# A change to a kernel

A Trainium2 kernel in raw Bass. Each change is traced through the code before it is run; then its result is given, and at the end why.

## The inputs

From the reference program:

~~~python
D_MODEL = 1024
BATCH = 1
SEQ = 256
DEPTH = 1
CHUNK = 64
Q_BLOCK = 128
EPS = 1e-6
DIFF_HEADS = 8
DIFF_DH = 64
DIFF_W = DIFF_HEADS * 2 * DIFF_DH
CH_HEADS = 8
CH_DH = 64
CH_W = CH_HEADS * CH_DH
CH_LEFT = 8
REL_CLIP = 128
PEER_HEADS = 8
PEER_NKEYS = 128
PEER_NEXP = PEER_NKEYS * PEER_NKEYS
PEER_DKEY = 128
PEER_TOPK = 16
PEER_BLOCK = 128
IN_SIZES = (DIFF_W, DIFF_W, DIFF_W, CH_W, CH_W, CH_W, D_MODEL, D_MODEL)
IN_COLS = sum(IN_SIZES)
IN_SPLITS = tuple(int(s) for s in np.cumsum(IN_SIZES)[:-1])
D_MIX = D_MODEL
D_LRU = D_MIX // 2
LRU_BLOCKS = 8
LRU_BLOCK = D_LRU // LRU_BLOCKS
CONV_WIDTH = 4
LRU_C = 8.0
N_HEADS = 8
N_KV_HEADS = 2
GQA_GROUP = N_HEADS // N_KV_HEADS
HEAD_DIM = (D_MIX - D_LRU) // N_HEADS
D_ATTN = N_HEADS * HEAD_DIM
WINDOW = 128
BLOCK_Q = 128
D_FF = 2816
RMS_EPS = 1e-6
D_IN = 2 * D_LRU + (N_HEADS + 2 * N_KV_HEADS) * HEAD_DIM
MASK_VALUE = -1e30
_drawn_inputs = setup_inputs
def setup_inputs(seed=0):
    out = dict(first_inputs(seed))
    for name, value in second_inputs(seed + 1).items():
        if name != "x":
            out[name + "_2"] = value
    return out
def setup_inputs(seed=0):
    import zlib
    import numpy as np
    out = dict(_drawn_inputs(seed))
    spreads = {}
    factors = {'b_gate': 8.0,
     'diff_lk1': 2.829,
     'diff_lq2': 2.92,
     'diff_subln_w': 4.194,
     'chunk_rel_bias': 5.658,
     'norm2_w': 8.0,
     'peer_wq': 2.976,
     'peer_keys': 2.977,
     'peer_u': 3.327,
     'peer_v': 2.956,
     'conv_b_2': 3.366,
     'b_rg_2': 42.749,
     'b_ig_2': 22.072,
     'sinks_2': 2.871,
     'ffn2_post_g_2': 3.737}
    for name, (base, spread) in spreads.items():
        noise = np.random.default_rng([zlib.crc32(name.encode()), seed]).standard_normal(out[name].shape)
        drawn = base * np.exp(spread * noise) if base else spread * noise
        out[name] = __import__('jax').numpy.asarray(drawn.astype(out[name].dtype))
    for name, factor in factors.items():
        out[name] = (out[name] * factor).astype(out[name].dtype)
    return out
~~~

## The kernel

This version passes the check below. Parts that the changes do not touch are left out, as marked.

~~~python
import numpy as np
import concourse.bass as bass
import concourse.mybir as mybir
from contextlib import ExitStack
F32 = mybir.dt.float32
F32R = mybir.dt.float32r
BF16 = mybir.dt.bfloat16
I32 = mybir.dt.int32
U32 = mybir.dt.uint32
ALU = mybir.AluOpType
ACT = mybir.ActivationFunctionType
AX = mybir.AxisListType
P = 128
T = 256
TT = T // P
D = 1024
KD = D // P
EPS = 1e-6
HEADS = 8
SUB = 64
PEER_H, NKEY, TOPK = 8, 128, 16
# ... lines 22 to 29 left out
RING = 4
AHEAD = RING - 1
_sizes = [("qk", 12), ("vd", 4), ("vc", 2), ("gate", 8), ("bd", 4), ("bc", 2), ("out", 4),
          ("wq", 4), ("pu", 64), ("pv", 64), ("gu1", 22), ("dn1", 11), ("in2", 7), ("wo", 4),
          ("gu2", 22), ("dn2", 11)]
CH = {}
NCH = 0
for _name, _n in _sizes:
    CH[_name] = NCH
# ... lines 39 to 41 left out
           ("in2", 7), ("gu2", 22)]
UN = {}
_n0 = 0
# ... lines 45 to 50 stand in the diff
GROUPS = T // GT
NORMS = ["norm1_w", "norm2_w", "final_norm_w", "ffn1_pre_g_2", "ffn1_post_g_2", "mix_pre_g_2",
         "g_attn", "mix_post_g_2", "ffn2_pre_g_2", "ffn2_post_g_2"]
def build_program(nc, A, out):
    ctx = ExitStack()
    with ctx:
        def sem(name):
            return ctx.enter_context(nc.semaphore(name))
        def sb(name, shape, dt=F32, at=ctx):
            return at.enter_context(nc.sbuf_tensor(name, shape, dt))
# ... lines 61 to 63 left out
        resid = sb("resid", [P, TT, D])
        xh = sb("xh", [P, KD, T], F32R)
        xl = sb("xl", [P, KD, T], F32R)
        wb = sb("wb", [P, 2, D])
# ... lines 68 to 78 left out
        ssq = sb("ssq", [P, TT])
        var = sb("var", [P, TT])
        nw_i = sb("nw_i", [P, TT], I32)
        nw_a = sb("nw_a", [P, TT])
        nw_b = sb("nw_b", [P, TT])
        rstd = sb("rstd", [P, TT])
        st = ExitStack()
        y = sb("y", [P, TT, D], at=st)
        junk = sb("junk", [P, D], at=st)
# ... lines 88 to 148 left out
        y_again = sb("y_again", [P, TT, D], at=st)
        junk_again = sb("junk_again", [P, D], at=st)
# ... lines 151 to 173 left out
        o2 = sb("o2", [P, TT, 4, P], at=st1)
# ... lines 175 to 189 left out
        hidden = nc.dram_tensor("hidden", (NKEY // 2, P, 2 * T), F32, kind="Internal").ap()
        acc = ctx.enter_context(nc.psum_tensor("acc", [P, 4, 512], F32))
        ub = ctx.enter_context(nc.psum_tensor("ub", [P, 2, 512], F32))
        mb = ctx.enter_context(nc.psum_tensor("mb", [P, 2, 512], F32))
# ... lines 194 to 196 left out
        c_done = sem("c_done")
        u_free = sem("u_free")
        c_read = sem("c_read")
        t_in = sem("t_in")
        t_ps = sem("t_ps")
        t_high = sem("t_high")
        t_low = sem("t_low")
        wb_in = [sem(f"wb_in{k}") for k in range(2)]
# ... lines 205 to 210 stand in the diff
        rb_ok = sem("rb_ok")
        keys_in = sem("keys_in")
        keys_go = sem("keys_go")
# ... lines 214 to 238 left out
        spill = [sem(f"spill{k}") for k in range(4)]
        fetch = [sem(f"fetch{k}") for k in range(4)]
        pool_go = sem("pool_go")
# ... lines 242 to 246 left out
        hd_g = sem("hd_g")
        hd_m = sem("hd_m")
        a_h = sem("a_h")
        a_l = sem("a_l")
# ... lines 251 to 262 left out
        la_e = sem("la_e")
        m2_ok = sem("m2_ok")
        mu_ok = sem("mu_ok")
# ... lines 266 to 272 stand in the diff
            return range(2 * j, 2 * j + 2)
        block = ctx.enter_context(nc.Block())
# ... lines 275 to 280 stand in the diff
                sp.wait_ge(w_low, c - RAW + 1)
                sp.dma_start(raw[:, slot, :],
                             stream[bass.ds(c, 1)].rearrange("a p n -> p (a n)")).then_inc(raw_in[slot], 16)
            pairs = (NCH - RAW) // 2
            with sp.Fori(0, pairs) as i:
                for j in range(2):
# ... lines 287 to 298 stand in the diff
                a = A[NORMS[n]]
                w = a.shape[1]
                pool.dma_start(wb[:, n % 2, 0:w], a.to_broadcast([P, w])).then_inc(wb_in[n % 2], 16)
# ... lines 302 to 311 left out
            pool.dma_start(lq[:, :, :], A["lq"].to_broadcast([P, 4 * SUB])
                           .rearrange("p (a b) -> p a b", a=4)).then_inc(par1, 16)
            pool.dma_start(subw[:, :], A["subln"].to_broadcast([P, P])).then_inc(par1, 16)
            pool.dma_start(bgate[:, :], A["b_gate"]).then_inc(par1, 16)
            pool.dma_start(rb[:, :, :], A["rel"]).then_inc(rb_in, 16)
# ... lines 317 to 328 left out
            pool.dma_start(keysT[:, :, :], A["keys"]).then_inc(keys_in, 16)
            pool.tensor_copy(iota8[:, :, :], iota[:, :, None].to_broadcast([P, NKEY, GT])
                             ).then_inc(iota_ok, 1)
            def store(n, k):
                pool.wait_ge(hd_g, n + 1)
# ... lines 334 to 358 stand in the diff
                n = i * 4 + (16 * q + j)
                if not (isinstance(n, int) and n + 4 >= 64):
                    load(n + 4, j)
                if isinstance(n, int):
                    if n + 2 < 64:
                        if (n + 2) % 16 == 0:
                            pool.wait_ge(g_sb, GROUPS * ((n + 2) // 16 + 1))
                        mp = (n + 2) % 32
                        gated(n + 2, (j + 2) % 4, slice(2 * mp, 2 * mp + 2))
# ... lines 368 to 374 stand in the diff
                    value_step(q, 3, j)
            for n in range(3, 6):
# ... lines 377 to 382 left out
            pool.dma_start(cols[:, :, :], A["cols"]).then_inc(par2, 16)
            pool.dma_start(sinkb[:, :, :], A["sinks"].to_broadcast([P, 8])
                           .rearrange("p (a b) -> p a b", a=4)).then_inc(par2, 16)
            pool.wait_ge(pool_c, 2 + 2)
            for g, name in enumerate(("w_rg", "w_ig")):
                for r in range(2):
                    pool.dma_start(bd[SUB * r:SUB * r + SUB, g, :, SUB * r:SUB * r + SUB],
                                   A[name][r]).then_inc(par2, 16)
# ... lines 391 to 398 left out
        def _(act):
            def split(c, slot):
                act.wait_ge(raw_in[slot % RAW], arrived(c, slot))
                if not isinstance(c, int) or c >= RING:
                    act.wait_ge(c_done, c - RING + 1)
                act.copy(wh[:, slot, :], raw[:, slot % RAW, :]).then_inc(w_high, 1)
            def arrived(c, slot):
                return ((c - slot % RAW) // RAW) * 16 + 16 if isinstance(c, int) else \
                    (c - slot % RAW) * (16 // RAW) + 16
            def ahead(c):
                if isinstance(c, int) and c + AHEAD < NCH:
                    split(c + AHEAD, (c + AHEAD) % RING)
            def ahead_at(c, cmod):
                split(c + AHEAD, (cmod + AHEAD) % RING)
            nt = [0]
            def transposed(dh, dl, tiles, to=0):
                for g in range(tiles // 2):
                    act.wait_ge(t_ps, nt[0] + 1)
                    act.copy(dh[:, to + 2 * g:to + 2 * g + 2, :],
                             acc[:, g, :].rearrange("p (a b) -> p a b", a=2)).then_inc(t_high, 1)
                    nt[0] += 1
            def read_acc(dst, stage, banks=4):
                act.wait_ge(c_done, CH[stage] + dict(_sizes)[stage])
                for b in range(banks):
# ... lines 423 to 431 stand in the diff
                act.copy(qkT[:, 2 * j:2 * j + 2, :],
                         ub[:, j % 2, :].rearrange("p (a b) -> p a b", a=2)).then_inc(u_free, 1)
            with act.Fori(1, 3) as i:
                for j in range(4):
                    ahead_at(i * 4 + j, j)
                    act.wait_ge(c_done, i * 4 + (j + 1))
                    act.copy(qkT[:, bass.ds(i * 8 + 2 * j, 2), :],
# ... lines 439 to 441 left out
            read_acc(vd, "vd")
            for c in range(CH["vc"], CH["vc"] + 2):
                ahead(c)
            read_acc(vc, "vc", banks=2)
            act.wait_ge(par1, 48)
            with act.Fori(0, 2) as i:
                for j in range(4):
                    ahead_at(i * 4 + (CH["gate"] + j), CH["gate"] + j)
                    act.wait_ge(c_done, i * 4 + (CH["gate"] + j + 1))
                    for k in range(2):
                        last = act.activation(gate[:, bass.ds(i * 8 + (2 * j + k), 1), :],
                                              ub[:, j % 2, k * T:k * T + T].rearrange("p (a b) -> p a b", a=1),
                                              ACT.Sigmoid, bias=bgate[:, bass.ds(i * 8 + (2 * j + k), 1)])
# ... lines 455 to 457 left out
            def attention(count, n0, sb_, pb_, pt_, mx_, r_, rr_, blocks_of, out_of, sink=False):
                def exps(n):
# ... lines 460 to 462 left out
                    for r in range(2):
                        act.activation(pb_[:, b, r, 0:nk], sb_[:, b, r, 0:nk], ACT.Exp,
                                       bias=mx_[:, b, r:r + 1], scale=-1.0,
                                       accum_out=r_[:, b, r:r + 1]).then_inc(at_ex, 1)
# ... lines 467 to 478 left out
                def output(n):
                    act.wait_ge(at_o, n0 + n + 1)
                    parts, dst = out_of(n)
                    w = P // parts
                    for r in range(parts):
                        last = act.activation(dst[:, r * w:r * w + w], mb[:, n % 2, r * w:r * w + w],
                                              ACT.Copy, scale=rr_[:, n % 4, r:r + 1])
# ... lines 486 to 497 left out
                      (2, oc[:, n % 2, (n - 16) // 2, :]))
            transposed(odh, odl, KD)
# ... lines 500 to 506 stand in the diff
                act.wait_ge(c_done, CH["wq"] + u + 1)
                act.copy(pqT[:, 2 * u:2 * u + 2, :],
                         ub[:, (UN["wq"] + u) % 2, :].rearrange("p (a b) -> p a b", a=2)).then_inc(u_free, 1)
            for n in range(4):
                tt, k = n // 2, n % 2
                act.wait_ge(sk_ps, n + 1)
                for s in range(2):
                    last = act.copy(sc12[:, tt, 4 * k:4 * k + 4, s, :],
                                    acc[:, 2 * k + s, :].rearrange("p (a b) -> p a b", a=4))
                last.then_inc(sk_sb, 1)
            CU, CV = CH["pu"], CH["pv"]
            def hidden_step(n, nmod):
                ahead_at(n + CU, CU + nmod)
                act.wait_ge(c_done, n + (CU + 1))
                if not isinstance(n, int) or n >= 4:
                    act.wait_ge(spill[nmod % 4], (n - nmod % 4) * 4)
                act.activation(hid[:, nmod % 4, :, :].rearrange("p a b -> p (a b)"), ub[:, nmod % 2, :],
                               ACT.Gelu).then_inc(hd_g, 1)
            for n in range(TOPK_U):
                hidden_step(n, n)
                for tt in range(TT):
# ... lines 528 to 530 left out
                    if n == min(16 * tt + 17, TOPK_U - 1):
                        act.wait_ge(ix_ps, tt + 1)
                        for k, dst in enumerate((i1T, i2T)):
                            act.copy(dst[:, tt * P:tt * P + P], mb[:, tt, k * P:k * P + P])
# ... lines 535 to 539 left out
            for q in range(2):
                with act.Fori(0, 4) as i:
                    for j in range(4):
                        hidden_step(i * 4 + (TOPK_U + 16 * q + j), j)
                        for g in range(2):
                            spread(i * 8 + (GROUPS * q + 2 * j + g), g,
                                   bass.ds(i * (8 * GT) + (2 * j + g) * GT, GT), q)
            def high_step(n, nmod):
                act.wait_ge(hd_m, n + 1)
                if not isinstance(n, int) or n >= 2:
                    act.wait_ge(c_done, n + (CV - 1))
                act.copy(ah[:, nmod % 2, :, :], hid[:, nmod % 4, :, :]).then_inc(a_h, 1)
            high_step(0, 0)
            def value_step(q, i, j):
                n = i * 4 + (16 * q + j)
                if not (isinstance(n, int) and n == 63):
                    high_step(n + 1, j + 1)
                ahead_at(n + CV, CV + j)
                if q in (1, 2):
                    for g in groups_at(i, j):
                        spread(i * 8 + (GROUPS * (q + 1) + g), g % 2,
                               bass.ds(i * (8 * GT) + g * GT, GT), (q + 1) % 2)
            for q in range(QG):
                if q in (1, 2):
                    act.wait_ge(hd_m, 16 * q)
                with act.Fori(0, 3) as i:
                    for j in range(4):
# ... lines 567 to 574 stand in the diff
                    ahead_at(c, cmod)
                    act.wait_ge(c_done, c + 1)
                    if not isinstance(n, int) or n >= 2:
                        act.wait_ge(f_f, n - 1)
                    act.activation(fs[:, b, :], ub[:, umod % 2, 0:T], ACT.Silu).then_inc(f_s, 1)
                for j in range(2):
                    hidden(C + j, C + j, U + j, U + j, nf + j, j % 2)
                with act.Fori(0, 5) as i:
                    for j in range(2, 6):
# ... lines 584 to 591 stand in the diff
                ahead(CH["in2"] + u)
                act.wait_ge(c_done, CH["in2"] + u + 1)
                b = (UN["in2"] + u) % 2
                src = ub[:, b, :].rearrange("p (a b) -> p a b", a=2)
                if u < 2:
                    act.copy(xin[:, 2 * u:2 * u + 2, CONV - 1:], src).then_inc(u_free, 1)
                elif u < 4:
                    act.activation(gl[:, 2 * u - 4:2 * u - 2, :], src, ACT.Gelu_apprx_tanh).then_inc(u_free, 1)
                elif u < 6:
                    act.copy(q2T[:, 2 * u - 8:2 * u - 6, :], src).then_inc(u_free, 1)
                else:
                    act.copy(q2T[:, 4, :], src[:, 0, :]).then_inc(u_free, 1)
# ... lines 604 to 608 left out
            for t in range(LT):
                act.wait_ge(rg_ps, t + 1)
                act.activation(gr[:, t, :], acc[:, t, 0:T], ACT.Sigmoid, bias=cols[:, 5, t:t + 1])
                act.activation(gi[:, t, :], acc[:, t, T:2 * T], ACT.Sigmoid, bias=cols[:, 6, t:t + 1]
# ... lines 613 to 618 left out
                      lambda n: (2, o2[:, n % 2, n // 2, :]), sink=True)
            act.wait_ge(m2_ok, 1)
            act.activation(th[:, :, :], th[:, :, :], ACT.Sqrt, scale=-1.0).then_inc(mu_ok, 1)
# ... lines 622 to 628 stand in the diff
            steps = [0]
            def link(ins):
                steps[0] += 1
                ins.then_inc(dve, 1)
                v.wait_ge(dve, steps[0])
            def low(c, slot):
                v.wait_ge(w_high, c + 1)
                v.tensor_tensor(wl[:, slot, :], raw[:, slot % RAW, :], wh[:, slot, :].bitcast(F32),
                                ALU.subtract).then_inc(w_low, 1)
            def ahead(c):
                if c + AHEAD < NCH:
                    low(c + AHEAD, (c + AHEAD) % RING)
            def ahead_at(c, cmod):
                low(c + AHEAD, (cmod + AHEAD) % RING)
            def rsqrt(dst, src, ti, ta, tb):
                link(v.tensor_scalar(ti, src.bitcast(I32), 1, None, ALU.logical_shift_right))
                link(v.tensor_scalar(dst.bitcast(I32), ti, -1.0, float(0x5F3759DF), ALU.mult, ALU.add))
                for _ in range(3):
                    link(v.tensor_tensor(ta, dst, dst, ALU.mult))
                    link(v.scalar_tensor_tensor(tb, ta, -0.5, src, ALU.mult, ALU.mult))
                    link(v.scalar_tensor_tensor(dst, tb, 1.5, dst, ALU.add, ALU.mult))
            nwb = [0]
            def rms(src, dst, scratch, factor=1.0, width=D):
                for tt in range(TT):
                    ins = v.tensor_tensor_reduce(scratch, src[:, tt, :], src[:, tt, :], 1.0, 0.0,
                                                 ALU.mult, ALU.add, ssq[:, tt:tt + 1])
                    link(ins)
                link(v.tensor_scalar(var[:, :], ssq[:, :], 1.0 / width, EPS, ALU.mult, ALU.add))
                rsqrt(rstd[:, :], var[:, :], nw_i[:, :], nw_a[:, :], nw_b[:, :])
                if factor != 1.0:
                    link(v.tensor_scalar(rstd[:, :], rstd[:, :], factor, None, ALU.mult))
                n = nwb[0]
                nwb[0] += 1
                v.wait_ge(wb_in[n % 2], 16 * (n // 2 + 1))
                for tt in range(TT):
                    last = v.scalar_tensor_tensor(dst[:, tt, :], src[:, tt, :], rstd[:, tt:tt + 1],
                                                  wb[:, n % 2, 0:width], ALU.mult, ALU.mult)
                    if tt == 0:
                        link(last)
                last.then_inc(wb_used, 1)
# ... lines 669 to 675 stand in the diff
                    v.tensor_tensor(dl[:, to + 2 * g:to + 2 * g + 2, :],
                                    acc[:, g, :].rearrange("p (a b) -> p a b", a=2),
# ... lines 678 to 688 stand in the diff
            v.memset(nd[0:SUB, T - SUB:T], MASKED).then_inc(nd_ok, 1)
            v.wait_ge(par1, 48)
            for k in range(2):
                link(v.tensor_tensor_reduce(lqj[:, :], lq[:, 2 * k, :], lq[:, 2 * k + 1, :], 1.0, 0.0,
# ... lines 693 to 698 stand in the diff
            for c in range(CH["vd"], CH["gate"]):
                ahead(c)
            with v.Fori(0, 2) as i:
# ... lines 702 to 705 left out
            link(v.tensor_scalar(lams[:, 5:6], lams[:, 4:5], -LAM_INIT, None, ALU.add))
            v.wait_ge(rb_ok, 1)
            def biased(n, n0, dst, bias_of, mx_, start_of):
                b, nk = n % 2, P * (1 + n % 2)
                v.wait_ge(at_sc, n0 + n + 1)
                for r in range(2):
                    last = v.tensor_tensor_reduce(dst[:, b, r, 0:nk], acc[:, 2 * b + r, 0:nk],
                                                  bias_of(n, r)[:, T - nk:T], -0.125, start_of(n, r),
                                                  ALU.add, ALU.min, mx_[:, b, r:r + 1])
# ... lines 715 to 720 left out
            def first_weights(n):
# ... lines 722 to 725 left out
                if n < 16:
# ... lines 727 to 729 left out
                    v.scalar_tensor_tensor(p_sb[:, b, 0, 0:nk], p_sb[:, b, 1, 0:nk], rc[:, b:b + 1],
                                           p_sb[:, b, 0, 0:nk], ALU.mult, ALU.add).then_inc(at_a, 1)
# ... lines 732 to 739 left out
            for tt in range(TT):
                for h in range(HEADS):
                    o = y[:, tt, h * P:h * P + P]
                    link(v.tensor_tensor_reduce(junk[:, 0:P], o, o, 1.0, 0.0, ALU.mult, ALU.add,
                                                sso[:, tt * 8 + h:tt * 8 + h + 1]))
            link(v.tensor_scalar(so[1][:, :], sso[:, :], 1.0 / P, EPS, ALU.mult, ALU.add))
            rsqrt(so[2][:, :], so[1][:, :], so[0][:, :], so[3][:, :], so[4][:, :])
            link(v.tensor_scalar(so[2][:, :], so[2][:, :], 1.0 - LAM_INIT, None, ALU.mult))
            for tt in range(TT):
# ... lines 749 to 752 left out
            go_transpose()
            go_transpose()
# ... lines 755 to 758 left out
            for u in range(4):
                ahead(CH["bd"] + u)
                n = UN["bd"] + u
                v.wait_ge(c_done, CH["bd"] + u + 1)
                v.tensor_tensor(mg[:, 2 * u:2 * u + 2, :], ub[:, n % 2, :].rearrange("p (a b) -> p a b", a=2),
                                gate[:, 2 * u:2 * u + 2, :], ALU.mult).then_inc(u_free, 1)
            for u in range(4):
# ... lines 766 to 768 left out
                v.wait_ge(c_done, CH["bc"] + u // 2 + 1)
# ... lines 770 to 774 left out
                link(v.tensor_tensor(m, m, gslice, ALU.add))
                link(v.tensor_copy(xh[:, 2 * u:2 * u + 2, :], m))
                v.tensor_tensor(xl[:, 2 * u:2 * u + 2, :], m, xh[:, 2 * u:2 * u + 2, :].bitcast(F32),
                                ALU.subtract).then_inc(bt_done, 1)
            v.wait_ge(bt_done, 4)
# ... lines 780 to 794 stand in the diff
            lowest = -3.0e38
            CU, CV = CH["pu"], CH["pv"]
# ... lines 797 to 808 left out
            for tt in range(TT):
                v.wait_ge(sk_sb, 2 * tt + 2)
                units = [(h, s) for h in range(PEER_H) for s in range(2)]
                def each(items, ops):
                    for k, it in enumerate(items):
                        ins = ops(*it)
                        if k == len(items) - 1:
                            link(ins)
# ... lines 817 to 824 left out
                link(v.tensor_tensor(cand[:, :, :].rearrange("p h (a b) -> p h a b", a=TOPK),
                                     v16[:, :, 0, :, None].to_broadcast(sq),
                                     v16[:, :, 1, None, :].to_broadcast(sq), ALU.add))
# ... lines 828 to 877 left out
            def gates_step(q, i, j):
                for g in range(2):
                    onehots(i * 8 + (GROUPS * q + 2 * j + g), g,
                            bass.ds(i * (8 * GT) + (2 * j + g) * GT, GT), q)
# ... lines 882 to 884 left out
            for q in range(2):
                with v.Fori(1 - q, 4) as i:
                    for j in range(4):
                        gates_step(q, i, j)
            def lowpart(n, k):
                v.wait_ge(a_h, n + 1)
                v.tensor_tensor(al[:, k % 2, :, :], hid[:, k % 4, :, :], ah[:, k % 2, :, :].bitcast(F32),
                                ALU.subtract).then_inc(a_l, 1)
            lowpart(0, 0)
            def value_step(q, i, j):
                n = i * 4 + (16 * q + j)
                if not (isinstance(n, int) and n == 63):
                    lowpart(n + 1, j + 1)
                if q in (1, 2):
                    for g in groups_at(i, j):
                        onehots(i * 8 + (GROUPS * (q + 1) + g), g % 2,
                                bass.ds(i * (8 * GT) + g * GT, GT), q + 1)
                ahead_at(n + CV, CV + j)
            for q in range(QG):
                with v.Fori(0, 3) as i:
                    for j in range(4):
# ... lines 906 to 916 stand in the diff
                    ahead_at(c, cmod)
                    v.wait_ge(f_s, n + 1)
                    if not isinstance(n, int) or n >= 2:
# ... lines 920 to 923 left out
                    v.tensor_copy(fh[:, dst, :], ff[:, b:b + 1, :]).then_inc(u_free, 1)
                    v.wait_ge(u_free, 2 + U - nf + n + 1)
                    v.tensor_tensor(fl[:, dst, :], ff[:, b:b + 1, :], fh[:, dst, :].bitcast(F32),
                                    ALU.subtract).then_inc(f_l, 1)
                for j in range(2):
                    hidden(C + j, C + j, U + j, nf + j, j % 2, slice(j, j + 1))
                with v.Fori(0, 5) as i:
                    for j in range(2, 6):
                        hidden(i * 4 + (C + j), C + j, U + j, i * 4 + (nf + j), j % 2,
# ... lines 933 to 947 stand in the diff
            v.wait_ge(par2, 96)
            lamc = cols[:, 7, :]
# ... lines 950 to 952 left out
            v.tensor_scalar(lsg[:, 2, :], lsg[:, 1, :], 1.0, None, ALU.add).then_inc(ls_z, 1)
            v.wait_ge(ls_e, 2)
            v.wait_ge(ls_z, 2)
            link(v.tensor_scalar(lsg[:, 2, :], lsg[:, 2, :], -1.0, None, ALU.add))
            link(v.tensor_scalar(lsg[:, 5, :], lsg[:, 2, :], 0.0, None, ALU.is_equal))
            link(v.tensor_tensor(lsg[:, 2, :], lsg[:, 2, :], lsg[:, 5, :], ALU.add))
            link(v.tensor_tensor(lsg[:, 3, :], lsg[:, 3, :], lsg[:, 5, :], ALU.add))
# ... lines 960 to 963 left out
            link(v.tensor_tensor(lsg[:, 3, :], lsg[:, 3, :], lsg[:, 4, :], ALU.add))
            link(v.tensor_scalar(lsg[:, 3, :], lsg[:, 3, :], -8.0, None, ALU.mult))
            v.wait_ge(u_free, 2 + UN["in2"] + 2)
            for t in range(LT):
                link(v.tensor_scalar(xc[:, t, :], xin[:, t, 0:T], cols[:, 0, t:t + 1], cols[:, 4, t:t + 1],
                                     ALU.mult, ALU.add))
                for w in range(1, CONV):
                    ins = v.scalar_tensor_tensor(xc[:, t, :], xin[:, t, w:w + T], cols[:, w, t:t + 1],
                                                 xc[:, t, :], ALU.mult, ALU.add)
                    if w < CONV - 1:
                        link(ins)
                ins.then_inc(xc_ok, 1)
            for t in range(LT):
                v.wait_ge(rg_sb, t + 1)
                ins = v.tensor_scalar(la[:, t, :], gr[:, t, :], lsg[:, 3, t:t + 1], None, ALU.mult)
            ins.then_inc(la_ok, 1)
# ... lines 980 to 983 left out
            v.scalar_tensor_tensor(th[:, :, :], gr[:, :, :], 1.0, th[:, :, :], ALU.add, ALU.mult
# ... lines 985 to 988 left out
            def win_weights(n):
# ... lines 990 to 994 left out
                link(v.tensor_tensor(rs2[:, b, :], rs2[:, b, :], es2[:, b, :], ALU.add))
# ... lines 996 to 999 left out
            for n in range(8):
                if n + 1 < 8:
                    win_bias(n + 1)
# ... lines 1003 to 1009 stand in the diff
            for t in range(LT):
                ins = v.tensor_tensor_scan(hs[:, t, :], la[:, t, :], gi[:, t, :], 0.0, ALU.mult, ALU.add)
            link(ins)
# ... lines 1013 to 1016 left out
            link(v.tensor_scalar(wv[:, :], ub[:, 0, 0:T], 1.0 / 512, EPS, ALU.mult, ALU.add))
            rsqrt(wr_[:, :], wv[:, :], wi_[:, :], wa_[:, :], wb_[:, :])
            for t in range(LT):
                ins = v.scalar_tensor_tensor(hs[:, t, :], hs[:, t, :], cols[:, 8, t:t + 1], wr_[:, :],
                                             ALU.mult, ALU.mult)
            link(ins)
            link(v.tensor_copy(xh[:, 0:LT, :], hs[:, :, :]))
            v.tensor_tensor(xl[:, 0:LT, :], hs[:, :, :], xh[:, 0:LT, :].bitcast(F32), ALU.subtract
                            ).then_inc(yl_ok, 1)
# ... lines 1026 to 1038 stand in the diff
            pe.wait_ge(consts, 3)
# ... lines 1040 to 1046 stand in the diff
                for g in range(tiles // 2):
                    for k in range(2):
                        for tt in range(TT):
                            col = (2 * g + k) * P
                            last = pe.transpose(acc[:, g, k * T + tt * P:k * T + tt * P + P],
                                                src[:, tt, col:col + P], ident[:, :])
                    last.then_inc(t_ps, 1)
                    nt[0] += 1
            def three(dst, stand, move, first, last):
                (sh, sl), (mh, ml) = stand, move
                pe.matmul(dst, sh, mh, start=first, stop=False)
                pe.matmul(dst, sh, ml, start=False, stop=False)
                return pe.matmul(dst, sl, mh, start=False, stop=last)
            def unit(slot, u, ubank, kt=KD, at=0, sh=xh, sl=xl, tiles=2):
                if u is not None:
# ... lines 1062 to 1069 left out
            def unit_chunk(c, cmod, u, umod, tiles=2):
                pe.wait_ge(w_low, c + 1)
                unit(cmod % RING, u, umod % 2, tiles=tiles).then_inc(c_done, 1)
            def acc_chunk(c, cmod, sh, sl, k0, first, last, width=2):
                pe.wait_ge(w_low, c + 1)
                slot = cmod % RING
                for k in range(4 // width):
                    for tt in range(TT):
                        for nb in range(width):
                            o = (k * width + nb) * 512
                            tok = slice(tt * P, tt * P + P)
                            ins = three(acc[:, tt * width + nb, :],
# ... lines 1082 to 1084 left out
                ins.then_inc(c_done, 1)
# ... lines 1086 to 1092 left out
            pe.wait_ge(c_read, 1)
# ... lines 1094 to 1099 left out
            def attention(count, n0, q_of, k_of, pb_, pt_, v_of, single_of):
# ... lines 1101 to 1120 left out
                def output(n):
# ... lines 1122 to 1125 left out
                    parts = 1 if single_of(n) else 2
# ... lines 1127 to 1140 left out
            pe.wait_ge(c_read, 2)
# ... lines 1142 to 1151 left out
            for u in range(4):
                pe.wait_ge(w_low, CH["bd"] + u + 1)
                n = UN["bd"] + u
                unit((CH["bd"] + u) % RING, n, n % 2, sh=odh, sl=odl).then_inc(c_done, 1)
            for c in range(CH["bc"], CH["bc"] + 2):
# ... lines 1157 to 1160 left out
                last.then_inc(c_done, 1)
# ... lines 1162 to 1182 left out
            def hidden_step(n, nmod):
                if not isinstance(n, int) or n >= 2:
                    pe.wait_ge(hd_g, n - 1)
# ... lines 1186 to 1192 left out
            def spread(n, b):
# ... lines 1194 to 1196 left out
                for k in range(GT):
                    dst = mb[:, b, k * QW:k * QW + QW]
# ... lines 1199 to 1219 left out
            def value_step(q, i, j, first=False, last=False):
                n = i * 4 + (16 * q + j)
                pe.wait_ge(a_l, n + 1)
                acc_chunk(n + CV, CV + j, ah[:, j % 2, :, :], al[:, j % 2, :, :], 0, first, last)
                if q in (1, 2):
                    for g in groups_at(i, j):
                        spread(i * 8 + (GROUPS * (q + 1) + g), g % 2)
# ... lines 1227 to 1261 left out
            last.then_inc(c_done, 1)
# ... lines 1263 to 1280 left out
            for k in range(4):
                acc_chunk(CH["wo"] + k, CH["wo"] + k, xh, xl, 2 * k, k == 0, k == 3)
            ffn("gu2", "dn2", FT)
def layout(inputs):
    n = {k: np.asarray(a) for k, a in inputs.items()}
# ... lines 1286 to 1296 left out
    s = np.split(w_in, [1024, 2048, 3072, 3584, 4096, 4608], axis=1)
    qd, kd, vd, qc, kc, vc, gates = s
    parts = {
        "qk": chunks(tiles(np.concatenate([qd, kd, qc, kc], axis=1))),
        "vd": wide(vd), "vc": wide(vc), "gate": chunks(tiles(gates)),
        "bd": chunks(tiles(n["w_branch_diff"][0])), "bc": chunks(tiles(n["w_branch_chunk"][0])),
        "out": wide(n["w_out"][0]), "wq": chunks(tiles(n["peer_wq"][0])),
    }
# ... lines 1305 to 1311 stand in the diff
        parts["dn" + name] = wide(n[f"{b}_w_down_2"][0])
    w2 = n["w_in_2"][0]
    def by_pair(a, axis):
        shape = a.shape[:axis] + (2, 4, SUB) + a.shape[axis + 1:]
        return a.reshape(shape).swapaxes(axis, axis + 1).reshape(a.shape)
    w2 = np.concatenate([w2[:, :1024], by_pair(w2[:, 1024:1536], 1), w2[:, 1536:]], axis=1)
    parts["in2"] = chunks(tiles(w2))
    wo = n["w_o_2"][0]
    parts["wo"] = wide(np.concatenate([wo[:512], by_pair(wo[512:], 0)], axis=0))
    stream = np.concatenate([np.asarray(parts[name]) for name, _ in _sizes], axis=0)
    def columns(a):
        return np.ascontiguousarray(a.reshape(-1, P).T)
    rev = np.pad(n["chunk_rel_bias"][0][:, ::-1], ((0, 0), (P - 1, P - 1)), mode="edge")
    rel = np.stack([rev[:, P - 1 - q:P - 1 - q + T] for q in range(P)])
    A = {
        "wstream": stream, "x": n["x"][0],
        "lq": np.concatenate([n["diff_lq1"], n["diff_lk1"], n["diff_lq2"], n["diff_lk2"]], axis=1),
# ... lines 1329 to 1331 left out
        "cols": np.stack([columns(n["conv_w_2"][0][k]) for k in range(CONV)]
                         + [columns(n[k][0]) for k in ("conv_b_2", "b_rg_2", "b_ig_2", "lru_lambda_2",
                                                       "g_lru_out_2")], axis=1),
# ... lines 1335 to 1338 left out
    for name in NORMS:
        if name not in A:
            A[name] = n[name].reshape(1, D)
    return {k: np.ascontiguousarray(a) for k, a in A.items()}
def kernel(**inputs):
# ... lines 1344 to 1347 left out
    A = {k: nc.dram_tensor(f"in_{k}", a.shape, mybir.dt.from_np(a.dtype), kind="ExternalInput").ap()
# ... lines 1349 to 1353 left out
~~~

## The check

Each version is built for the chip and then run in the instruction-level simulator with its race detector on. The run must end, and the outputs must be finite and agree with the reference within bounds. A version can fail by a data race, a semaphore race, a deadlock, NaN or inf, wrong values, a read of memory that it has not written, or a refusal by the build. The simulator fills memory that was never written with NaN and refuses most reads of bytes that still belong to an earlier tile.

## Change 1, to the kernel above

~~~diff
--- before.py
+++ after.py
@@ -45,6 +45,7 @@
 for _name, _n in _usizes:
     UN[_name] = _n0
     _n0 += _n
+LAST_R = 2 * 6
 QG = 4
 QW = NKEY // QG
 GT = 8
@@ -205,6 +206,9 @@
         wb_used = sem("wb_used")
         x_in = sem("x_in")
         x_out = sem("x_out")
+        r_ok = sem("r_ok")
+        sq_ok = sem("sq_ok")
+        rs_ok = sem("rs_ok")
         consts = sem("consts")
         par1 = sem("par1")
         rb_in = sem("rb_in")
@@ -266,7 +270,6 @@
         yq_ok = sem("yq_ok")
         ss_ps = sem("ss_ps")
         yl_ok = sem("yl_ok")
-        done = sem("done")
         def groups_at(i, j):
             if isinstance(i, int):
                 return range(4 * j, 4 * j + 4) if j < 2 else ()
@@ -275,6 +278,7 @@
         @block.sync
         def _(sp):
             stream = A["wstream"]
+            sp.dma_start(resid[:, :, :], A["x"].rearrange("(a p) d -> p a d", p=P)).then_inc(x_in, 16)
             for c in range(RAW):
                 sp.dma_start(raw[:, c, :], stream[c]).then_inc(raw_in[c % RAW], 16)
             def load(c, slot):
@@ -287,12 +291,12 @@
                     load(i * 2 + (RAW + j), j)
             for c in range(RAW + 2 * pairs, NCH):
                 load(c, c % RAW)
-            sp.wait_ge(done, 1)
-            sp.dma_start(out.rearrange("(a p) d -> p a d", p=P), resid[:, :, :]).then_inc(x_out, 16)
-            sp.wait_ge(x_out, 16)
+            for tt in range(TT):
+                sp.wait_ge(r_ok, LAST_R + tt + 1)
+                sp.dma_start(out[tt * P:tt * P + P, :], resid[:, tt, :]).then_inc(x_out, 16)
+            sp.wait_ge(x_out, 32)
         @block.gpsimd
         def _(pool):
-            pool.dma_start(resid[:, :, :], A["x"].rearrange("(a p) d -> p a d", p=P)).then_inc(x_in, 16)
             def load_wb(n):
                 if n >= 2:
                     pool.wait_ge(wb_used, n - 1)
@@ -334,25 +338,24 @@
                 pool.sem_inc(pool_go, 1)
                 pool.dma_start(hidden[bass.ds(n, 1)].rearrange("a p n -> p (a n)"),
                                hid[:, k, :, :].rearrange("p a b -> p (a b)")).then_inc(spill[k], 16)
-            def load(n, k, first=False):
-                if first:
-                    pool.wait_ge(spill[k], 16 * 16)
-                else:
-                    pool.wait_ge(a_l, n - 3)
-                    pool.sem_inc(pool_go, 1)
+            def load(n, k):
+                pool.wait_ge(a_l, n - 3)
+                pool.sem_inc(pool_go, 1)
                 pool.dma_start(hid[:, k, :, :].rearrange("p a b -> p (a b)"),
                                hidden[bass.ds(n, 1)].rearrange("a p n -> p (a n)")).then_inc(fetch[k], 16)
-            with pool.Fori(0, 16) as i:
+            with pool.Fori(0, 15) as i:
                 for k in range(4):
                     store(i * 4 + k, k)
-            for k in range(4):
-                load(k, k, first=True)
             def gated(n, k, mp):
-                pool.wait_ge(fetch[k], (n - k) * 4 + 16)
-                pool.sem_inc(pool_go, 1)
+                if not isinstance(n, int) or n >= 4:
+                    pool.wait_ge(fetch[k], (n - k) * 4)
+                    pool.sem_inc(pool_go, 1)
                 pool.tensor_tensor(hid[:, k, :, :], hid[:, k, :, :], G[:, mp, :], ALU.mult
                                    ).then_inc(hd_m, 1)
+            for k in range(4):
+                pool.wait_ge(spill[k], 15 * 16)
             pool.wait_ge(g_sb, GROUPS)
+            pool.wait_ge(hd_g, 64)
             gated(0, 0, slice(0, 2))
             gated(1, 1, slice(2, 4))
             def value_step(q, i, j):
@@ -368,7 +371,10 @@
                 else:
                     gated(n + 2, (j + 2) % 4, bass.ds(i * 8 + (2 * (16 * (q % 2) + j + 2)), 2))
             for q in range(QG):
-                with pool.Fori(0, 3) as i:
+                if q == 0:
+                    for j in range(4):
+                        value_step(0, 0, j)
+                with pool.Fori(1 if q == 0 else 0, 3) as i:
                     for j in range(4):
                         value_step(q, i, j)
                 for j in range(4):
@@ -423,9 +429,32 @@
                     tt, nb = (b // 2, b % 2) if banks == 4 else (b, 0)
                     last = act.copy(dst[:, tt, nb * 512:nb * 512 + 512], acc[:, b, :])
                 last.then_inc(c_read, 1)
-            for c in range(AHEAD):
+            nsq, nr, nrs = [0], [0], [0]
+            def squares(src_of, scratch, ready=True):
+                for tt in range(TT):
+                    if ready:
+                        nr[0] += 1
+                        act.wait_ge(r_ok, nr[0])
+                    if nsq[0]:
+                        act.wait_ge(sq_ok, nsq[0])
+                    act.activation(scratch[:, :], src_of(tt), ACT.Square, accum_out=ssq[:, tt:tt + 1]
+                                   ).then_inc(sq_ok, 1)
+                    nsq[0] += 1
+            def resid_of(tt):
+                return resid[:, tt, :]
+            def acc_of(tt):
+                return acc[:, 2 * tt:2 * tt + 2, :].rearrange("p a b -> p (a b)")
+            def scaled(dst):
+                nrs[0] += 1
+                act.wait_ge(rs_ok, nrs[0])
+                act.activation(dst[:, 1, :], dst[:, 1, :], ACT.Copy, scale=rstd[:, 1:2]).then_inc(t_in, 1)
+            act.wait_ge(x_in, 16)
+            squares(resid_of, junk, ready=False)
+            for c in range(AHEAD - 1):
                 split(c, c)
+            scaled(y)
             transposed(xh, xl, KD)
+            split(AHEAD - 1, AHEAD - 1)
             for j in range(4):
                 ahead(j)
                 act.wait_ge(c_done, j + 1)
@@ -500,7 +529,8 @@
             transposed(och, ocl, 4)
             for c in range(CH["bd"], CH["bd"] + 6 + 4):
                 ahead(c)
-            read_acc(y, "out")
+            squares(resid_of, junk)
+            scaled(y)
             transposed(xh, xl, KD)
             for u in range(4):
                 ahead(CH["wq"] + u)
@@ -567,8 +597,10 @@
                         value_step(q, i, j)
                 for j in range(4):
                     value_step(q, 3, j)
-            read_acc(y_again, "pv")
+            squares(resid_of, junk_again)
             def ffn(gu, dn, nf):
+                squares(resid_of, junk_again)
+                scaled(y_again)
                 transposed(xh, xl, KD)
                 C, U = CH[gu], UN[gu]
                 def hidden(c, cmod, u, umod, n, b):
@@ -584,8 +616,11 @@
                         hidden(i * 4 + (C + j), C + j, i * 4 + (U + j), U + j, i * 4 + (nf + j), j % 2)
                 for c in range(CH[dn], CH[dn] + 11):
                     ahead(c)
-                read_acc(y_again, dn)
+                act.wait_ge(c_done, CH[dn] + 11)
+                squares(acc_of, junk_again, ready=False)
             ffn("gu1", "dn1", 0)
+            squares(resid_of, junk_again)
+            scaled(y_again)
             transposed(xh, xl, KD)
             act.wait_ge(x2_sb, 3)
             for u in range(7):
@@ -622,7 +657,8 @@
             transposed(xh, xl, 4, to=4)
             for c in range(CH["wo"], CH["wo"] + 4):
                 ahead(c)
-            read_acc(y_again, "wo")
+            act.wait_ge(c_done, CH["wo"] + 4)
+            squares(acc_of, junk_again, ready=False)
             ffn("gu2", "dn2", 22)
         @block.vector
         def _(v):
@@ -669,7 +705,41 @@
                 v.wait_ge(wb_used, n + 1)
             nt = [0]
             def go_transpose():
-                v.engine_nop().then_inc(t_in, 1)
+                v.engine_nop().then_inc(t_in, 2)
+            nsq = [0]
+            def weighted(src_of, dst):
+                n = nwb[0]
+                nwb[0] += 1
+                v.wait_ge(wb_in[n % 2], 16 * (n // 2 + 1))
+                for tt in range(TT):
+                    last = v.tensor_tensor(dst[:, tt, :], src_of(tt), wb[:, n % 2, :], ALU.mult)
+                last.then_inc(wb_used, 1)
+                nsq[0] += 2
+                v.wait_ge(sq_ok, nsq[0])
+                link(v.tensor_scalar(var[:, :], ssq[:, :], 1.0 / D, EPS, ALU.mult, ALU.add))
+                rsqrt(rstd[:, :], var[:, :], nw_i[:, :], nw_a[:, :], nw_b[:, :])
+                v.wait_ge(wb_used, n + 1)
+            def resid_of(tt):
+                return resid[:, tt, :]
+            def acc_of(tt):
+                return acc[:, 2 * tt:2 * tt + 2, :].rearrange("p a b -> p (a b)")
+            def norm(dst):
+                weighted(resid_of, dst)
+                v.engine_nop().then_inc(rs_ok, 1)
+                v.tensor_scalar(dst[:, 0, :], dst[:, 0, :], rstd[:, 0:1], None, ALU.mult).then_inc(t_in, 1)
+            nr = [0]
+            def next_resid(ins):
+                nr[0] += 1
+                ins.then_inc(r_ok, 1)
+            def add_norm(stage, scratch, factor=1.0):
+                v.wait_ge(c_done, CH[stage] + dict(_sizes)[stage])
+                weighted(acc_of, scratch)
+                if factor != 1.0:
+                    link(v.tensor_scalar(rstd[:, :], rstd[:, :], factor, None, ALU.mult))
+                for tt in range(TT):
+                    next_resid(v.scalar_tensor_tensor(resid[:, tt, :], scratch[:, tt, :], rstd[:, tt:tt + 1],
+                                                      resid[:, tt, :], ALU.mult, ALU.add))
+                v.wait_ge(r_ok, nr[0])
             def transposed(dh, dl, tiles, to=0):
                 for g in range(tiles // 2):
                     v.wait_ge(t_high, nt[0] + 1)
@@ -678,11 +748,10 @@
                                     dh[:, to + 2 * g:to + 2 * g + 2, :].bitcast(F32),
                                     ALU.subtract).then_inc(t_low, 1)
                     nt[0] += 1
-            for c in range(AHEAD):
+            v.wait_ge(x_in, 16)
+            norm(y)
+            for c in range(AHEAD - 1):
                 low(c, c)
-            v.wait_ge(x_in, 16)
-            rms(resid, y, junk[:, :])
-            go_transpose()
             v.wait_ge(consts, 3)
             link(v.scalar_tensor_tensor(nd[:, :], ndi[:, :], -1.0, ndi[:, :], ALU.mult, ALU.min))
             link(v.tensor_scalar(nd[:, :], nd[:, :], 8.0, None, ALU.mult))
@@ -693,6 +762,7 @@
                                             ALU.mult, ALU.add, lams[:, k:k + 1]))
             v.engine_nop().then_inc(lam_s, 2)
             transposed(xh, xl, KD)
+            low(AHEAD - 1, AHEAD - 1)
             with v.Fori(0, 3) as i:
                 for j in range(4):
                     ahead_at(i * 4 + j, j)
@@ -780,15 +850,13 @@
             v.engine_nop().then_inc(keys_go, 1)
             for c in range(CH["out"], CH["out"] + 4):
                 ahead(c)
-            ncd = [2]
-            def add_acc(src):
-                ncd[0] += 1
-                v.wait_ge(c_read, ncd[0])
+            def add_acc(stage):
+                v.wait_ge(c_done, CH[stage] + dict(_sizes)[stage])
                 for tt in range(TT):
-                    link(v.tensor_tensor(resid[:, tt, :], resid[:, tt, :], src[:, tt, :], ALU.add))
-            add_acc(y)
-            rms(resid, y, junk[:, :])
-            go_transpose()
+                    next_resid(v.tensor_tensor(resid[:, tt, :], resid[:, tt, :], acc_of(tt), ALU.add))
+                v.wait_ge(r_ok, nr[0])
+            add_acc("out")
+            norm(y)
             transposed(xh, xl, KD)
             for u in range(4):
                 ahead(CH["wq"] + u)
@@ -906,11 +974,14 @@
                         value_step(q, i, j)
                 for j in range(4):
                     value_step(q, 3, j)
-            add_acc(y_again)
-            rms(resid, resid, junk_again[:, :])
+            add_acc("pv")
+            weighted(resid_of, y_again)
+            for tt in range(TT):
+                next_resid(v.tensor_scalar(resid[:, tt, :], y_again[:, tt, :], rstd[:, tt:tt + 1], None,
+                                           ALU.mult))
+            v.wait_ge(r_ok, nr[0])
             def ffn(gu, dn, nf):
-                rms(resid, y_again, junk_again[:, :])
-                go_transpose()
+                norm(y_again)
                 transposed(xh, xl, KD)
                 C, U = CH[gu], UN[gu]
                 def hidden(c, cmod, umod, n, b, dst):
@@ -933,15 +1004,10 @@
                                bass.ds(i * 4 + j, 1))
                 for c in range(CH[dn], CH[dn] + 11):
                     ahead(c)
-                ncd[0] += 1
-                v.wait_ge(c_read, ncd[0])
-                rms(y_again, y_again, junk_again[:, :], factor=0.5)
-                for tt in range(TT):
-                    link(v.tensor_tensor(resid[:, tt, :], resid[:, tt, :], y_again[:, tt, :], ALU.add))
+                add_norm(dn, y_again, factor=0.5)
             ffn("gu1", "dn1", 0)
             v.engine_nop().then_inc(par2_go, 1)
-            rms(resid, y_again, junk_again[:, :])
-            go_transpose()
+            norm(y_again)
             transposed(xh, xl, KD)
             for u in range(7):
                 ahead(CH["in2"] + u)
@@ -1003,7 +1069,7 @@
                 win_weights(n)
             v.wait_ge(at_d, 32)
             o2f = o2[:, :, :, :].rearrange("p a b c -> p a (b c)")
-            rms(o2f, o2f, junk_again[:, 0:512], width=512)
+            rms(o2f, o2f, y_again[:, 0, 0:512], width=512)
             go_transpose()
             v.wait_ge(mu_ok, 1)
             link(v.tensor_tensor(gi[:, :, :], gi[:, :, :], th[:, :, :], ALU.mult))
@@ -1026,13 +1092,8 @@
             transposed(xh, xl, 4, to=4)
             for c in range(CH["wo"], CH["wo"] + 4):
                 ahead(c)
-            ncd[0] += 1
-            v.wait_ge(c_read, ncd[0])
-            rms(y_again, y_again, junk_again[:, :])
-            for tt in range(TT):
-                link(v.tensor_tensor(resid[:, tt, :], resid[:, tt, :], y_again[:, tt, :], ALU.add))
+            add_norm("wo", y_again)
             ffn("gu2", "dn2", 22)
-            v.engine_nop().then_inc(done, 1)
         @block.tensor
         def _(pe):
             pe.sem_inc(u_free, 2)
@@ -1040,7 +1101,7 @@
             nt = [0]
             nin = [0]
             def transpose(src, tiles):
-                nin[0] += 1
+                nin[0] += 2
                 pe.wait_ge(t_in, nin[0])
                 if nt[0]:
                     pe.wait_ge(t_low, nt[0])
@@ -1305,7 +1366,7 @@
     u = n["peer_u"][0].reshape(NKEY, NKEY, KD, P).transpose(1, 3, 2, 0)
     u = u.reshape(NKEY // 2, 2, P, D).transpose(0, 2, 1, 3).reshape(NKEY // 2, P, CW)
     w = n["peer_v"][0].reshape(NKEY, NKEY // 2, 2 * D).transpose(1, 0, 2)
-    parts["pu"], parts["pv"] = u, w
+    parts["pu"], parts["pv"] = np.concatenate([u[4:], u[:4]], axis=0), w
     for name, b in (("1", "ffn1"), ("2", "ffn2")):
         gu = tiles(n[f"{b}_w_gu_2"][0]).reshape(2, FT, P, D).transpose(1, 2, 0, 3).reshape(FT, P, CW)
         parts["gu" + name] = gu
~~~

### Trace

1. Hunks in order.
- `LAST_R = 2 * 6` is new, and so are `r_ok`, `sq_ok` and `rs_ok`. `done` goes.
- SP loads `resid`. The output leaves in two DMAs behind `r_ok`.
- Pool stores 60 hidden blocks instead of 64, drops the first four loads, and gates `hid` slots 0 to 3 directly.
- ACT takes over the squares (`ssq`, `junk`, `junk_again`) and scales token tile 1. The `read_acc` calls for out, pv, dn and wo go.
- DVE gets `weighted`, `norm`, `add_norm` and a new `add_acc`. `go_transpose` adds 2 to `t_in`.
- The wide rms uses `y_again` as scratch. PE waits on `t_in` in twos.
- The host layout rotates `pu` by four blocks.

2. Startup. SP issues the `resid` load, and ACT and DVE both wait `x_in` >= 16. ACT squares tile 0 and tile 1, taking `sq_ok` to 2. DVE writes `y`, waits `sq_ok` >= 2, and computes `rstd` through linked steps. ACT splits chunks 0 and 1 before `scaled(y)`, then 2 after the transposes. DVE's `low` calls follow the same order. PE needs chunk 0 only after the transposes, so no circular wait appears.

3. Could ACT scale `y[:, 1]` before DVE has written it? The last multiply raises `wb_used`, `weighted` ends with `v.wait_ge(wb_used, n + 1)`, and only then comes `rs_ok`. The first multiply precedes it on the strict FIFO datapath. `rstd` was closed by `link`. ACT waits `rs_ok`, so the write and both reads are ordered.

4. `t_in`: a norm gives 1 from DVE and 1 from ACT, and `go_transpose` gives 2. PE adds 2 per transpose. At the first one PE waits for 2 and both tiles must arrive. The next norm's increments need residual work downstream of that transpose, so they cannot substitute for it.

5. Does ACT overwrite `ssq` while DVE still uses it? At out, ACT waits `r_ok` 1 and 2, which come after the initial norm. For dn and wo, ACT waits for `c_done`, which depends on the preceding transpose and hence on DVE having read `ssq`. The wide rms writes `ssq` before wo completes. These reuses close.

6. The Pool pipeline. The stream now has `u[4:]` at steps 0 to 59 and `u[:4]` at 60 to 63. Step 0 therefore computes block 4, step 30 block 34, step 59 block 63, and steps 60 to 63 blocks 0 to 3. Those last four remain in `hid` slots 0 to 3. Pool waits for spill 15*16 = 240 on each slot and `hd_g` >= 64, so blocks 0 to 3 are present when gated. ACT's last reuse, step 60, waits spill0 >= 60*4 = 240, exactly fifteen stores. There is no deadlock in this handover.

7. Where do the stored blocks go? `store(i * 4 + k, k)` writes `hidden[bass.ds(n, 1)]`. Row 0 gets block 4, row 30 gets block 34, and row 59 gets block 63. With `pool.Fori(0, 15)` the last n is 14*4+3 = 59. Rows 60, 61, 62 and 63 have no writer.

8. Which rows come back? `value_step` calls `load(n + 4, j)`, whose body reads `hidden[bass.ds(n, 1)]` with that larger n. At value n = 0 it fetches row 4, which holds block 8, while `pv` and `G` expect block 4. At value n = 26 it fetches row 30, holding block 34 instead of 30. Could an offset in the call undo the rotation? The printed call and body contain none, and `v` is not rotated.

9. At q = 3, i = 3, j = 0, n is 60 and loading stops. The preceding values 56 to 59 issue `load(60, 0)` through `load(63, 3)`. Inside the last Fori, i = 2 covers n = 56 to 59, so these loads really execute. They read rows 60 to 63, which the simulator holds as NaN because nothing wrote them. The later gate multiplies that data, ACT copies it, and PE accumulates it. The old loop bound of 16 supplied those four rows. This is certain on any schedule that reaches value 56.

10. Fetch waits: value 4 waits `fetch[0]` >= 16, its first load. Value 60 waits (60-0)*4 = 240, its fifteenth. The count agrees, so the unwritten rows are reached and consumed.

11. Later, dn and wo let ACT run `squares(acc_of, ...)` and DVE run `weighted(acc_of, ...)` after the same `c_done`. Both start on `acc` banks 0 and 1 across all quadrants. Does a semaphore separate those two reads? DVE waits `sq_ok` only after its multiplies, so none does. The Trainium skill's PSUM page states that simultaneous VectorE and ScalarE reads of one bank and quadrant collide too. This hazard comes after the pv phase.

12. Final count of `next_resid`: out 2, pv 4, final normalisation 6, dn1 8, wo 10, dn2 12. SP waits `LAST_R + tt + 1`, so 13 and 14. The new semaphore has no other increment in the diff. This wait cannot be met even if everything earlier finishes, a certain hang at the end.

13. Operand check: elementwise multiplies take at most one PSUM input, and `ACT.Square` over two banks is an engine read. Scratch writes stay in SBUF. Pool touches only SBUF. None of these stops the kernel before the PEER phase.

14. Ranking: unwritten DRAM rows are read during the pv value phase, before the ffn bank collision and before SP's impossible final wait. The forecast is therefore a read of never-written memory, with NaN as its symptom. The final deadlock is the fallback if that read is not reported at once.

Verdict before the run: it reads memory that it has not written, or goes out of bounds (chance of passing: 2 in 100).

### Result

The version produced NaN or inf.

~~~text
NonfiniteError: hidden has 65536 nan elements, 100%
~~~

## Trying a fix

Steps 8 and 9 found it: the message's 65536 nan elements are one `hidden` row, 128 by 512, unwritten from row 60 on. A repair must make `load` read row n - 4, where block n lies. Step 12's `LAST_R`, one stage too high, needs mending too.

~~~diff
--- before.py
+++ after.py
@@ -46,5 +46,5 @@
     UN[_name] = _n0
     _n0 += _n
-LAST_R = 2 * 6
+LAST_R = 2 * 5
 QG = 4
 QW = NKEY // QG
@@ -343,5 +343,5 @@
                 pool.sem_inc(pool_go, 1)
                 pool.dma_start(hid[:, k, :, :].rearrange("p a b -> p (a b)"),
-                               hidden[bass.ds(n, 1)].rearrange("a p n -> p (a n)")).then_inc(fetch[k], 16)
+                               hidden[bass.ds(n - 4, 1)].rearrange("a p n -> p (a n)")).then_inc(fetch[k], 16)
             with pool.Fori(0, 15) as i:
                 for k in range(4):
~~~

Loads 4 to 63 now read rows 0 to 59, all stored before the `spill` waits pass, and each row holds the block that `pv` and `G` expect. SP waits for 11 and 12, the last two of twelve `r_ok` increments. The remaining risks are a left-out PE wait on `c_read` above 2, and the two engines' reads of `acc` at dn and wo from step 11, which the patch leaves. Passing is likely, since reads alone make no data race. Chance of passing: 85 in 100.

The patched version failed with a data race.

~~~text
PsumBankConflict: PSUM bank conflict (core 0): DVE READ(acc) and the earlier Activation READ(acc) both use PSUM bank 0, partitions 0-31, and nothing orders them: the earlier instruction is Activation instruction #671 and engine DVE is only synchronized with Activation instructions through #670. Two engines may not access one 2048-byte PSUM bank within the same 32-partition quadrant at the same time, reads included and whether or not their bytes overlap (here partitions 0-127 on Activation and 0-127 on DVE): the bank is one single-ported RAM per partition and the hardware does not arbitrate. On trn2 the NEFF runs to completion and NRT reports TRAINIUM_NC_ERROR_TYPE_PSUM_COLLISION (NRT_EXEC_COMPLETED_WITH_ERR, code 1004), a colliding read can return corrupted data and a colliding Activation or DVE write is mostly dropped; measured for every pairing of a PE write, an Activation read or write and a DVE read or write in one block, clean across quadrants and across banks. Order the two with a semaphore wait, or put them on different banks. (neuron-cc's scheduler fences such pairs, in a pas
~~~

### A second try, on top of the first

The row fault is gone: the run now stops on step 11's collision, which the first patch left. DVE READ(acc) and Activation instruction #671 share bank 0, partitions 0-31, and DVE is synchronized only through #670, likely ACT's last `split`; the message's end is cut. After the last dn chunk both engines wait on the same `c_done`. ACT squares `acc_of(0)` from banks 0 and 1, while `weighted(acc_of, scratch)` multiplies those banks; its wait on `sq_ok` comes after both multiplies. The new `squares(acc_of, ...)` calls set this off, at dn and at wo alike. A repair must order the two reads per token tile. A wait in `weighted` serves every `add_norm`, and the `resid` norms, which read no PSUM, can keep their overlap.

~~~diff
--- before.py
+++ after.py
@@ -713,4 +713,6 @@
                 v.wait_ge(wb_in[n % 2], 16 * (n // 2 + 1))
                 for tt in range(TT):
+                    if src_of is acc_of:
+                        v.wait_ge(sq_ok, nsq[0] + tt + 1)
                     last = v.tensor_tensor(dst[:, tt, :], src_of(tt), wb[:, n % 2, :], ALU.mult)
                 last.then_inc(wb_used, 1)
~~~

DVE reads banks 0 and 1 only after ACT's square of tile 0, and banks 2 and 3 only after that of tile 1. Before each call `nsq[0]` equals the squares already counted, so the two waits name exactly the new increments, and ACT needs nothing from DVE between them, so no cycle forms. The risks are a later fault that the collision hid, at in2, wo or the final stores behind `LAST_R`; none is visible in the printed lines. Chance of passing: 88 in 100.

The patched version passed the check.

The pass confirms the row shift and the per-tile waits together; no chip run was made. `LAST_R` was not tested alone, though the twelve `r_ok` increments support it. The patch cures the faults and gives up the overlap of the two engines' reads on the same `acc` tile. The first try's "reads alone make no data race" is false: two reads of one PSUM bank failed it. The "must" in each try is too strong: `store` could write row n + 4 while `load` keeps row n, and DVE could wait for both squares before its first multiply. That #670 is a `split` rests on a guess.

## Why change 1 failed

The deciding rule for the first fault is the check's own: never-written memory holds NaN. Before the change step n computed block n, 64 stores filled the rows, and each load read its own block's row.

The second fault rests on the PSUM rule that step 11 names. Before the change only ACT read `acc` at dn and wo, through `read_acc`, and DVE then waited on `c_read` and read the SBUF copy.

On a chip. By the code, rows 4 to 59 would return blocks 8 to 63 against the unrotated `pv`, and rows 60 to 63 would return whatever DRAM held (not run).

The trace in hindsight. The forecast was right, and the first run reported it as the NaN that step 14 called its symptom. Steps 7 to 9 decided it.

Step 11 is confirmed by the second run, which stopped on the bank conflict once the rows matched. It deserved a place in step 14's fallback, ahead of the final deadlock.

Step 12 holds by count: `r_ok` ends at 12 while SP waits for 13 and 14. No run reached that wait unpatched. The patched version has `LAST_R = 2 * 5`, so the waits are 11 and 12.

To carry over. When a change rotates the order in which blocks are computed and spilled to DRAM, list the rows stored and the rows loaded, with the block each holds, for the first and last trip. Matching semaphore counts, as on `fetch` and `spill` here, do not show that the rows match. When two engines access one PSUM bank in the same 32-partition quadrant, reads included, look for a semaphore that orders the two accesses; a wait that both share does not.
